# A change to a kernel

A Trainium2 kernel in raw Bass for eight cores. Each change is traced through the code before it is run; then its result is given, and at the end why.

## The inputs

From the reference program:

~~~python
D_MODEL = 1024
BATCH = 4
SEQ = 8192
DEPTH = 2
A_WIDTH = D_MODEL // 2
CONV_WIDTH = 3
B_WIDTH = D_MODEL // 2
POOL_WINDOWS = (2, 4, 8, 16)
B_GROUPS = len(POOL_WINDOWS)
B_GROUP_DIM = B_WIDTH // B_GROUPS
EVEN_IN = 4 * A_WIDTH + 2 * B_WIDTH
EVEN_MIX = A_WIDTH + B_WIDTH
C_WIDTH = D_MODEL
C_HEADS = 8
C_HEAD_DIM = C_WIDTH // C_HEADS
CHUNK = 128
ODD_IN = 3 * C_WIDTH
N_EVEN = (DEPTH + 1) // 2
N_ODD = DEPTH // 2
EPS = 1e-6
def setup_inputs(seed: int = 0) -> dict:
    key = jax.random.key(seed)
    ks = jax.random.split(key, 16)
    f32 = jnp.float32
    nrm = lambda k, shape, s: jax.random.normal(k, shape, f32) * s
    return {
        "x": nrm(ks[0], (BATCH, SEQ, D_MODEL), 1.0),
        "pre_norm": 1.0 + nrm(ks[1], (DEPTH, D_MODEL), 0.05),
        "post_norm": 1.0 + nrm(ks[2], (DEPTH, D_MODEL), 0.05),
        "even_w_in": nrm(ks[3], (N_EVEN, D_MODEL, EVEN_IN), D_MODEL ** -0.5),
        "even_conv_w": nrm(ks[4], (N_EVEN, CONV_WIDTH, A_WIDTH), CONV_WIDTH ** -0.5),
        "even_pool_w": nrm(ks[5], (N_EVEN, B_GROUPS, B_GROUP_DIM, B_GROUP_DIM), B_GROUP_DIM ** -0.5),
        "even_pool_scale": 1.0 + nrm(ks[6], (N_EVEN, B_WIDTH), 0.1),
        "even_w_out": nrm(ks[7], (N_EVEN, EVEN_MIX, D_MODEL), EVEN_MIX ** -0.5),
        "odd_w_in": nrm(ks[8], (N_ODD, D_MODEL, ODD_IN), D_MODEL ** -0.5),
        "odd_ln_g": 1.0 + nrm(ks[9], (N_ODD, C_WIDTH), 0.05),
        "odd_ln_b": nrm(ks[10], (N_ODD, C_WIDTH), 0.02),
        "odd_w_s": nrm(ks[11], (N_ODD, C_HEADS, CHUNK, CHUNK), CHUNK ** -0.5),
        "odd_b_s": 1.0 + nrm(ks[12], (N_ODD, C_HEADS, CHUNK), 0.1),
        "odd_w_out": nrm(ks[13], (N_ODD, C_WIDTH, D_MODEL), C_WIDTH ** -0.5),
    }
~~~

## The kernel

This version passes the check below. Parts that the changes do not touch are left out, as marked.

~~~python
import numpy as np
import concourse.bass as bass
import concourse.mybir as mybir
from concourse.bass_utils import run_bass_kernel_spmd
from contextlib import ExitStack
F32 = mybir.dt.float32
BF16 = mybir.dt.bfloat16
AF = mybir.ActivationFunctionType
ALU = mybir.AluOpType
NCORES = 8
D = 1024
T = 512
NT = 8
NB = 2 * NT
HAL = 16
EPS = 1e-6
RD = 1.0 / 32
NA = 112
NA2 = 256
RING = 6
NPE = 2
def layer_of(k):
    return 0 if k < NT else 1
def _order():
    st = [("ldp", 0, 0), ("ldp", 0, 1), ("ldp", 0, 2), ("ldp", 0, 3), ("ldp", -1, 0),
          ("w0", 0, 0), ("sq", 0, 0), ("var", 0, 0), ("sq", 0, 1), ("var", 0, 1), ("w0", 0, 1), ("w0", 0, 3), ("pre", 0, 0), ("pre", 0, 1),
          ("sq", 0, 2), ("var", 0, 2), ("tr", 0, 0), ("sq", 0, 3), ("var", 0, 3), ("tr", 0, 1), ("pre", 0, 2),
          ("pre", 0, 3), ("tr", 0, 2), ("tr", 0, 3), ("w0", 0, 4),
          ("sq", -1, 0), ("var", -1, 0), ("pre", -1, 0), ("wx", 0, 0), ("plw", 0, 0), ("w0", 0, 2), ("wx", 0, 1), ("w0", 0, 6), ("w0", 0, 7),
          ("w0", 0, 5), ("wx", 0, 2), ("w0", 0, 9), ("w0", 0, 10)]
    for k in range(NB):
        p, n = k - 1, k + 1
        last = n == NB
        def nxt(*kinds):
            return [] if last else [(kind, n, i) for kind, i in kinds]
        def prv(*kinds):
            return [] if p < 0 else [(kind, p, i) for kind, i in kinds]
# ... lines 38 to 49 left out
        def out(u):
            return prv(("out", u), ("pvar", u))
        if k == 0:
# ... lines 53 to 56 left out
            st += [("A", 0, 2), ("A", -1, 2), ("sq", 1, 0), ("var", 1, 0), ("conv", 0, 2), ("B", -1, 1), ("B", 0, 1)]
            st += [("sq", 1, 1), ("var", 1, 1), ("fold", 0, 2), ("pre", 1, 0), ("pre", 1, 1)]
            st += [("A", 0, 3), ("sq", 1, 2), ("var", 1, 2), ("A", -1, 3), ("tr", 1, 0), ("tr", 1, 1), ("B", -1, 2)]
            st += [("sq", 1, 3), ("var", 1, 3), ("pre", 1, 2), ("fold", 0, 3), ("pre", 1, 3), ("conv", 0, 3), ("B", 0, 2), ("tr", 1, 2)]
            st += [("tr", 1, 3), ("late", 0, 2), ("B", -1, 3), ("B", 0, 3)]
        elif k == 1:
# ... lines 63 to 65 left out
            st += [("pst", p, 1)] + mid2 + [("B", k, 1)] + nxt(("ssum", 0), ("var", 0), ("sq", 2))
            st += [("A", k, 2)] + nxt(("sq", 3), ("pre", 0), ("pre", 1)) + [("out", p, 2), ("pvar", p, 2), ("conv", k, 2)]
            st += [("pst", p, 2)] + mid3 + nxt(("tr", 0)) + [("B", k, 2)] + nxt(("ssum", 1), ("var", 1), ("tr", 1))
            st += [("A", k, 3)] + nxt(("pre", 2), ("pre", 3), ("tr", 2), ("tr", 3), ("gm", 0))
            st += [("out", p, 3), ("pvar", p, 3), ("conv", k, 3), ("pst", p, 3), ("B", k, 3)]
        elif layer_of(k) == 0:
# ... lines 72 to 74 left out
            st += prv(("pst", 0)) + mid1
            st += [("A", k, 1)] + nxt(("pre", 0), ("pre", 1)) + [("conv", k, 1)]
            st += prv(("out", 1), ("pvar", 1)) + nxt(("sq", 2)) + prv(("pst", 1)) + mid2
            if k == 2:
# ... lines 79 to 83 left out
            st += prv(("out", 2), ("pvar", 2)) + [("conv", k, 2)] + [("setup1", 2, 0), ("setup2", 2, 0)] * (k == 2)
            st += prv(("pst", 2)) + mid3 + nxt(("pre", 2), ("pre", 3)) + [("B", k, 2)]
            if k == NT - 1:
                st += [("wuz", k, h) for h in range(3, 6)]
# ... lines 88 to 93 left out
        elif k == NT:
# ... lines 95 to 100 left out
            st += [("S", k, 2), ("H", k, 2), ("yh", k, 2), ("wout1", k, 2)] + nxt(("ssum", 0), ("var", 0), ("sq", 3))
            st += [("out", p, 2), ("pvar", p, 2)] + nxt(("pre", 0), ("pre", 1)) + [("pst", p, 2)] + mid3 + [("wout1", k, 3)]
            st += [("S", k, 3), ("H", k, 3), ("yh", k, 3)] + nxt(("tr", 0), ("ssum", 1), ("var", 1))
            st += [("S", k, 4), ("H", k, 4), ("yh", k, 4)] + nxt(("tr", 1), ("pre", 2), ("pre", 3))
            st += [("S", k, 5), ("H", k, 5), ("yh", k, 5)] + nxt(("tr", 2))
            st += [("out", p, 3), ("pvar", p, 3)] + nxt(("tr", 3), ("gm", 0)) + [("pst", p, 3)]
            st += [("S", k, 6), ("H", k, 6), ("yh", k, 6)]
            st += [("S", k, 7), ("H", k, 7), ("yh", k, 7)]
        else:
# ... lines 110 to 113 left out
            st += [("V", k, 3), ("vn", k, 3)] + nxt(("ssum", 0), ("var", 0)) + [("out", p, 1), ("pvar", p, 1)]
            st += [("H", k, 0), ("pst", p, 1)] + mid2 + [("S", k, 0), ("yh", k, 0)] + nxt(("pre", 0))
            st += [("S", k, 1), ("H", k, 1), ("yh", k, 1)] + nxt(("pre", 1))
            st += [("S", k, 2), ("H", k, 2), ("yh", k, 2)] + nxt(("tr", 0), ("sq", 2))
            st += [("out", p, 2), ("pvar", p, 2)] + nxt(("tr", 1), ("sq", 3)) + [("pst", p, 2)] + mid3
            st += [("ldr", k, 2), ("ldr", k, 3)] * last
            st += [("S", k, 3), ("H", k, 3), ("yh", k, 3)] + nxt(("ssum", 1), ("var", 1))
            st += [("S", k, 4), ("H", k, 4), ("yh", k, 4)] + nxt(("pre", 2))
            st += [("S", k, 5), ("H", k, 5), ("yh", k, 5)] + nxt(("pre", 3), ("tr", 2))
            st += ([("out", p, 3), ("pvar", p, 3)] + nxt(("tr", 3), ("gm", 0)) + [("pst", p, 3)]) * (not last)
            st += [("S", k, 6), ("H", k, 6), ("yh", k, 6)]
# ... lines 125 to 130 left out
ORDER = _order()
def _numbered(kinds):
    return {s: n + 1 for n, s in enumerate(s for s in ORDER if s[0] in kinds)}
def build_nc():
    TOK = NT * T
# ... lines 136 to 153 left out
    with es:
        def sb(name, shape, dtype):
            return es.enter_context(nc.sbuf_tensor(name, shape, dtype))
        def ps(name, shape, dtype):
            return es.enter_context(nc.psum_tensor(name, shape, dtype))
        def sem(name):
            return es.enter_context(nc.semaphore(name))
# ... lines 161 to 182 left out
        cst = sb("cstA", [128, NA], F32)
# ... lines 184 to 191 left out
        psO = ps("psO", [128, D], F32)
        s_cst, s_blk, s_wst, s_bsb, s_plw = [
            sem(n) for n in ("cst_in", "blk_in", "wst_in", "bsb_in", "plw_in")]
        s_gpo = [sem(f"gpo{l}_in") for l in range(2)]
# ... lines 196 to 236 left out
        nSq, nVar, nPre, nTr, nA, nB, nV, nH, nS, nOut, nSt = [
            _numbered((kind,)) for kind in ("sq", "var", "pre", "tr", "A", "B", "V", "H", "S", "out", "st")]
        realA = {s: n + 1 for n, s in enumerate(s for s in ORDER if s[0] == "A" and s[1] >= 0)}
        realB = {s: n + 1 for n, s in enumerate(s for s in ORDER if s[0] == "B" and s[1] >= 0)}
# ... lines 241 to 256 left out
        def bank(s, part):
            n = number[s, part] % 6
            return psG[n // 2][:, (n % 2) * 512:(n % 2 + 1) * 512]
# ... lines 260 to 271 left out
        def pso(k, u):
            return psO[:, :] if k < NB - 1 or u == 3 else psG[u][:, :]
        @block.sync
        def _(e):
            def ring_free(s):
                n = use[s] - RING
                if n < 0:
                    return
                kind, k, u = uses[n]
                if kind == "ldp":
                    e.wait_ge(a_xs, nPre["pre", k, u])
                    if k < 1:
                        e.wait_ge(d_xs, nPre["pre", k, u])
                else:
                    e.wait_ge(*stored["st", k, u])
            for s in ORDER:
                kind, k, u = s
                if kind in ("ldp", "ldr"):
                    ti = max(k, 0) % NT
                    rows = HAL if k < 0 else 128
                    src = xh_d if k < 0 else (x_d if layer_of(k) == 0 else x1_d)[ti * T + u * 128:ti * T + u * 128 + 128, :]
                    ring_free(s)
                    if layer_of(k) == 1:
                        e.wait_ge(*stored["st", k - NT, u])
                    if s == ("ldp", 1, 0):
                        e.wait_ge(s_w0[6], 16)
                    if s == ("ldp", 1, 2):
                        e.wait_ge(s_w0[9], 16)
                    if parts_of(s) == 1:
                        e.dma_start(out=row(kind, k, u)[0:rows, :], in_=src).then_inc(loaded(kind, k, u)[0], 16)
                    else:
                        for a in range(4):
                            e.dma_start(out=row(kind, k, u)[32 * a:32 * a + 32, :].rearrange("j (g e) -> j g e", g=4),
                                        in_=src[:, 256 * a:256 * a + 256].rearrange("(g j) e -> j g e", j=32)
                                        ).then_inc(loaded(kind, k, u)[0], 16)
                    if s == ("ldp", 0, 1):
                        e.dma_start(out=cst[:, :], in_=cst_d[:, :]).then_inc(s_cst, 16)
                    if s == ("ldp", 1, 3):
                        e.dma_start(out=cst2[:, :], in_=cst2_d[:, :]).then_inc(s_blk, 16)
                        e.wait_ge(s_wo0[1], 16)
                        e.dma_start(out=gpo[:, 0, :], in_=gpo_d[:, 0:D]).then_inc(s_gpo[0], 16)
                    if s == ("ldp", 3, 3):
                        e.dma_start(out=gpo[:, 1, :], in_=gpo_d[:, D:2 * D]).then_inc(s_gpo[1], 16)
                    if s == ("ldp", 2, 3):
                        e.dma_start(out=wm, in_=wst_d[:, :]).then_inc(s_wst, 16)
                        e.dma_start(out=cterm[:, :, :], in_=bsb_d.rearrange("p (h t) -> p h t", h=8)).then_inc(s_bsb, 16)
                elif kind == "st":
                    ti = k % NT
                    dst = (x1_d if layer_of(k) == 0 else out_d)[ti * T + u * 128:ti * T + u * 128 + 128, :]
                    if k < NB - 1:
                        e.wait_ge(g_add, nOut["out", k, u])
                    elif u == 3:
                        for eh in range(2):
                            e.wait_ge(d_to, nOut["out", k, u] + eh)
                            e.dma_start(out=dst[:, eh * 512:(eh + 1) * 512],
                                        in_=row("ldr", k, u)[:, eh * 512:(eh + 1) * 512]).then_inc(stored[s][0], 16)
                        continue
                    else:
                        e.wait_ge(d_to, nOut["out", k, u])
                    e.dma_start(out=dst, in_=row("ldr", k, u)[:, :]).then_inc(stored[s][0], 16)
            for r in range(RING):
                e.wait_ge(s_st[r], 16 * out_of[r])
        @block.tensor
        def _(e):
            def bank_free(s, part):
                n = number[s, part] - 6
                if n >= 0:
                    released(*units[n])
            def released(q, part):
                if part == "ha" or part == "gc":
                    e.wait_ge(d_h, nA[q])
                elif part == "xa":
                    e.wait_ge(a_xa, nA[q])
                elif part == "za":
                    e.wait_ge(a_za, realA[q])
                elif part == "gb":
                    e.wait_ge(d_g, realA[q])
                elif part == "xp":
                    e.wait_ge(a_xp, nB[q])
                elif part == "zp":
                    e.wait_ge(a_zp, realB[q])
                elif part == "f0":
                    e.wait_ge(a_fold, 2 * q[2] + 1)
                elif part == "f1":
                    e.wait_ge(a_fold, 2 * q[2] + 2)
                elif part == "v0":
                    e.wait_ge(a_vn, 2 * nV[q] - 1)
                elif part == "v1":
                    e.wait_ge(a_vn, 2 * nV[q])
                elif part == "z":
                    e.wait_ge(a_zh, nH[q])
                elif part == "u":
                    e.wait_ge(d_uz, nH[q])
                elif part == "s":
                    e.wait_ge(d_sv, nS[q])
                elif part == "t":
                    e.wait_ge(d_hT, nHT[q])
                elif part == "q":
                    e.wait_ge(d_var, nSum1["var", q[1], q[2]])
                elif part == "r0":
                    e.wait_ge(s_cterm, 4)
                elif part == "r1":
                    e.wait_ge(s_cterm, 8)
            def chunk(slot, dst, rhs, ready=None):
                for dk in range(8):
                    if ready is not None:
                        rows_ready(ready, dk)
                    i = e.matmul(out=dst, lhsT=Win[:, slot, dk, :], rhs=rhs[:, dk, :], start=(dk == 0), stop=(dk == 7))
                return i
            def first_half(pair):
                e.wait_ge(d_hT, nHT["tr", 0, 1])
                e.wait_ge(s_w0[pair], 16)
                for i in (2 * pair, 2 * pair + 1):
                    part = parts["A"][i]
                    bank_free(("A", 0, 0), part)
                    chunk(i, bank(("A", 0, 0), part)[:, 0:256], hT[0][:, :, 0:256])
            def rows_ready(k, dk):
                if k >= NPE:
                    e.wait_ge(d_gm, 8 * (k - NPE) + dk + 1)
                elif dk == 0:
                    e.wait_ge(d_hT, nHT["tr", k, 3] - (k == 0))
                elif dk == 4 and k == 0:
                    e.wait_ge(d_hT, nHT["tr", 0, 3])
            def warm(n):
                for _ in range(n):
                    e.matmul(out=psO[:, 0:512], lhsT=vbuf[:, 0, 0:128], rhs=vbuf[:, 0, 0:512], start=True, stop=True)
            e.wait_ge(s_warm, 1)
            for s in ORDER:
                kind, k, j = s
                if kind == "tr" and k < NPE:
                    if k == 0:
                        warm((14, 4, 4, 0)[j])
                    if k == 0 and j == 3:
                        first_half(0)
                    if k == 0 and j == 0:
                        e.wait_ge(s_ident, 1)
                    rows = HAL if k < 0 else 128
                    xi = xs[(nXs["sq", k, j] - 1) % 4]
                    dst = bank(s, "t").bitcast(BF16)
                    e.wait_ge(a_xs, nPre["pre", k, j])
                    if k < 1:
                        e.wait_ge(d_xs, nPre["pre", k, j])
                    bank_free(s, "t")
                    for dk in range(8):
                        i = e.transpose(out=dst[:, dk * 128:dk * 128 + rows], in_=xi[0:rows, dk * 128:(dk + 1) * 128],
                                        identity=identb[0:rows, 0:rows])
                    i.then_inc(p_tr, 1)
                    if k == 0 and j == 3:
                        warm(4)
                        first_half(1)
                elif kind in ("A", "B") and k < 0:
                    e.wait_ge(d_hT, nHT["tr", -1, 0])
                    if kind == "A":
                        bank_free(s, "ha")
                        e.wait_ge(s_w0[3 * j], 16)
                        chunk(6 * j, bank(s, "ha")[:, 0:HAL], hTh)
                        chunk(6 * j + 1, bank(s, "ha")[:, HAL:2 * HAL], hTh).then_inc(p_ch, 1)
                    else:
                        bank_free(s, "xp")
                        e.wait_ge(a_fold, 2 * j + 2)
                        chunk(6 * j + 4, bank(s, "xp")[:, 0:HAL], hTh).then_inc(p_ch, 1)
                elif kind in ("A", "B"):
                    if s == ("A", 0, 0):
                        for i, part in enumerate(parts["A"]):
                            chunk(i, bank(s, part)[:, 256:512], hT[0][:, :, 256:512],
                                  0 if i == 0 else None).then_inc(p_ch, 1)
                        continue
                    for i, part in enumerate(parts[kind]):
                        if k == 0 and i % 2 == 0:
                            e.wait_ge(s_w0[3 * j + (2 if kind == "B" else i // 2)], 16)
                        bank_free(s, part)
                        chunk(6 * j + (4 if kind == "B" else 0) + i, bank(s, part), hT[par(k)],
                              k if s == ("A", k, 0) and i == 0 else None).then_inc(p_ch, 1)
                elif kind == "ssum":
                    if k == NPE and j == 0:
                        e.wait_ge(s_blk, 16)
                    e.wait_ge(a_sq, nSq["sq", k, 2 * j + 1])
                    bank_free(s, "q")
                    e.matmul(out=bank(s, "q")[:, 0:8], lhsT=blk, rhs=c_ss(k, 8 * j, 8 * j + 8), start=True,
                             stop=True).then_inc(p_ss, 1)
                elif kind == "fold":
                    e.wait_ge(s_plw, 16)
                    e.wait_ge(s_wxp[j], 16)
                    for dk in range(8):
                        part = f"f{dk // 4}"
                        if dk % 4 == 0:
                            bank_free(s, part)
                        i = e.matmul(out=bank(s, part)[:, dk % 4 * 128:dk % 4 * 128 + 128],
                                     lhsT=wxp[:, j, dk * 128:(dk + 1) * 128], rhs=plw[:, j, :], start=True, stop=True)
                        if dk % 4 == 3:
                            i.then_inc(p_fold, 1)
                elif kind == "V":
                    if nV[s] == 1:
                        e.wait_ge(s_wv, 64)
                    for eh in range(2):
                        part = f"v{eh}"
                        bank_free(s, part)
                        for dk in range(8):
                            if j == 0 and eh == 0:
                                rows_ready(k, dk)
                            i = e.matmul(out=bank(s, part), lhsT=hT[par(k)][:, dk, j * 128:(j + 1) * 128],
                                         rhs=Wv[:, dk, eh * 512:(eh + 1) * 512], start=(dk == 0), stop=(dk == 7))
                        i.then_inc(p_v, 1)
                elif kind == "H":
                    if k == NT:
                        e.wait_ge(s_wz[j], 16)
                    for i, part in enumerate(("z", "u")):
                        bank_free(s, part)
                        chunk(2 * j + i, bank(s, part), hT[par(k)]).then_inc(p_ch, 1)
                elif kind == "S":
                    bank_free(s, "s")
                    e.wait_ge(a_vn, 2 * nV["V", k, 3])
                    for tt in range(4):
                        i = e.matmul(out=bank(s, "s")[:, tt * 128:(tt + 1) * 128],
                                     lhsT=vbuf[:, tt, j * 128:(j + 1) * 128], rhs=wsT[:, j, :], start=True, stop=True)
                    i.then_inc(p_sv, 1)
                elif kind == "setup1":
                    e.wait_ge(s_ones, 1)
                    e.wait_ge(s_masked, 1)
                    for half in range(2):
                        bank_free(s, f"r{half}")
                        e.matmul(out=bank(s, f"r{half}"), lhsT=onesf[:, :], rhs=wm[:, half * 512:(half + 1) * 512],
                                 start=True, stop=True).then_inc(s_rows, 1)
                elif kind == "out":
                    l = layer_of(k)
                    if k == NB - 1 and j < 3:
                        for b in (2 * j, 2 * j + 1):
                            released(*units[max(n for n in range(len(units)) if n % 6 == b)])
                    elif nOut[s] > 1:
                        e.wait_ge(d_to, nOut["out", NB - 2, 3] if k == NB - 1 else nOut[s] - 1)
                    if l == 0:
                        e.wait_ge(g_ya, realA["A", k, 3])
                        e.wait_ge(d_yb, realB["B", k, 3])
                    else:
                        e.wait_ge(g_yh, nH["H", k, 7])
                    if k in (0, NT):
                        for q in range(4) if l == 0 else ():
                            e.wait_ge(s_wo0[q], 16)
                        if l == 1:
                            e.wait_ge(s_wo1, 64)
                    for eh in range(2):
                        for ck in range(8):
                            i = e.matmul(out=pso(k, j)[:, eh * 512:(eh + 1) * 512],
                                         lhsT=yT[par(k)][:, ck, j * 128:(j + 1) * 128],
                                         rhs=Wout[l][:, ck, eh * 512:(eh + 1) * 512], start=(ck == 0), stop=(ck == 7))
                        if eh == 1 or s == ("out", NB - 1, 3):
                            i.then_inc(p_out, 1)
        @block.scalar
        def _(e):
            e.wait_ge(s_zero, 1)
            e.activation(out=small[:, 281:282], in_=small[:, 280:281], func=AF.Square).then_inc(a_table, 1)
            for s in ORDER:
                kind, k, j = s
                if kind == "sq":
                    rows = HAL if k < 0 else 128
                    e.wait_ge(*loaded("ldp", k, j))
                    q = next((q for q in nXs if nXs[q] == nXs[s] - 4), None)
                    if q is not None and q[1] < NPE:
                        e.wait_ge(p_tr, nTr["tr", q[1], q[2]])
                    elif q is not None:
                        e.wait_ge(d_tr, nTr["tr", q[1], q[2]] - 4 * NPE - 1)
                    if k >= NPE:
                        for g in range(4):
                            i = e.activation(out=xs[(nXs[s] - 1) % 4][:, g * 256:(g + 1) * 256],
                                             in_=row("ldp", k, j)[:, g * 256:(g + 1) * 256], func=AF.Square,
                                             scale=RD, accum_out=c_ss(k, 4 * j + g, 4 * j + g + 1))
                        i.then_inc(a_sq, 1)
                        continue
                    e.activation(out=xs[(nXs[s] - 1) % 4][0:rows, :], in_=row("ldp", k, j)[0:rows, :], func=AF.Square,
                                 scale=RD, accum_out=c_ss(k, j, j + 1)[0:rows, :]).then_inc(a_sq, 1)
                elif kind == "pre":
                    rows = HAL if k < 0 else 128
                    e.wait_ge(g_r, nVar[var_of(k, j)])
                    xi = xs[(nXs["sq", k, j] - 1) % 4]
                    if k >= NPE:
                        for g in range(4):
                            i = e.activation(out=xi.rearrange("p (c g i) -> p c g i", c=8, g=4)[:, :, g, :],
                                             in_=row("ldp", k, j)[:, g * 256:(g + 1) * 256].rearrange(
                                                 "p (c i) -> p c i", c=8),
                                             func=AF.Copy, scale=c_r(k, 4 * j + g, 4 * j + g + 1))
                        i.then_inc(a_xs, 1)
                        continue
                    h = 2 if k < 1 else 4
                    e.activation(out=xi.rearrange("p (c a i) -> p a c i", c=8, a=4)[0:rows, 0:h],
                                 in_=row("ldp", k, j).rearrange("p (a c i) -> p a c i", a=4, c=8)[0:rows, 0:h],
                                 func=AF.Copy, scale=c_r(k, j, j + 1)[0:rows, :]).then_inc(a_xs, 1)
                elif kind == "fold":
                    for half in range(2):
                        e.wait_ge(p_fold, 2 * j + 1 + half)
                        e.activation(out=Win[:, 6 * j + 4, 4 * half:4 * half + 4, :].rearrange("p k n -> p (k n)"),
                                     in_=bank(s, f"f{half}"), func=AF.Copy).then_inc(a_fold, 1)
                elif kind == "A" and k < 0:
                    e.wait_ge(p_ch, nCh[s, "ha"])
                    if nA[s] > 2:
                        e.wait_ge(d_h, nA[s] - 2)
                    e.activation(out=tmpa[nA[s] % 2][:, 0:2], in_=bank(s, "ha")[:, HAL - 2:HAL],
                                 func=AF.Copy).then_inc(a_xa, 1)
                elif kind == "A":
                    e.wait_ge(p_ch, nCh[s, "xa"])
                    if nA[s] > 2:
                        e.wait_ge(d_h, nA[s] - 2)
                    e.activation(out=tmpa[nA[s] % 2][:, :], in_=bank(s, "xa"), func=AF.Copy).then_inc(a_xa, 1)
                    e.wait_ge(p_ch, nCh[s, "za"])
                    if realA[s] > 2:
                        e.wait_ge(g_ya, realA[s] - 2)
                    e.activation(out=tmps[realA[s] % 2][:, :], in_=bank(s, "za"), func=AF.Silu).then_inc(a_za, 1)
                elif kind == "B" and k < 0:
                    e.wait_ge(p_ch, nCh[s, "xp"])
                    e.activation(out=xpbuf[j][:, 0:HAL], in_=bank(s, "xp")[:, 0:HAL], func=AF.Copy).then_inc(a_xp, 1)
                elif kind == "B":
                    e.wait_ge(p_ch, nCh[s, "xp"])
                    if k > 0:
                        e.wait_ge(d_xh, realB["B", k - 1, j])
                    e.activation(out=xpbuf[j][:, HAL:HAL + T], in_=bank(s, "xp"), func=AF.Copy).then_inc(a_xp, 1)
                    e.wait_ge(p_ch, nCh[s, "zp"])
                    if realB[s] > 2:
                        e.wait_ge(d_yb, realB[s] - 2)
                    e.activation(out=tmpz[realB[s] % 2][:, :], in_=bank(s, "zp"), func=AF.Silu).then_inc(a_zp, 1)
                elif kind == "vn":
                    e.wait_ge(d_nm, nV["V", k, j])
                    if k > NT:
                        e.wait_ge(p_sv, nS["S", k - 1, 7])
                    for eh in range(2):
                        e.activation(out=vbuf[:, j, eh * 512:(eh + 1) * 512], in_=bank(("V", k, j), f"v{eh}"),
                                     func=AF.Identity, bias=c_ln(k, j, 16, 17),
                                     scale=c_ln(k, j, 15, 16)).then_inc(a_vn, 1)
                elif kind == "H":
                    e.wait_ge(p_ch, nCh[s, "z"])
                    if nH[s] > 2:
                        e.wait_ge(g_yh, nH[s] - 2)
                    else:
                        e.wait_ge(g_ya, len(realA))
                    e.activation(out=tmph[nH[s] % 2][:, :], in_=bank(s, "z"), func=AF.Silu).then_inc(a_zh, 1)
                elif kind == "out":
                    e.wait_ge(p_out, nOut[s])
                    if k == NB - 1 and j == 3:
                        for eh in range(2):
                            e.wait_ge(p_out, nOut[s] + eh)
                            e.activation(out=vbuf[:, j, eh * 512:(eh + 1) * 512],
                                         in_=pso(k, j)[:, eh * 512:(eh + 1) * 512], func=AF.Square,
                                         scale=RD, accum_out=c_pss(k, j + eh)).then_inc(a_po, 1)
                        continue
                    if k == NB - 1:
                        e.activation(out=vbuf[:, j, :], in_=pso(k, j), func=AF.Square,
                                     scale=RD, accum_out=c_pss(k, j)).then_inc(a_po, 1)
                        continue
                    if nOut[s] > 2:
                        e.wait_ge(g_add, nOut[s] - 2)
                    e.activation(out=tmpo[nOut[s] % 2][:, :], in_=pso(k, j), func=AF.Square,
                                 scale=RD, accum_out=c_pss(k, j)).then_inc(a_po, 1)
        @block.vector
        def _(e):
            nSum = 0
            for s in ORDER:
                kind, k, j = s
                l = layer_of(k)
                if s == ("B", 0, 2):
                    continue
                if kind == "late":
                    kind, s = "B", ("B", k, j)
                if kind == "var" and k >= NPE:
                    lo, hi = vcols(k, j)
                    e.wait_ge(p_ss, 2 * (k - NPE) + j + 1)
                    e.tensor_scalar(out=c_var(k, lo, hi), in0=bank(("ssum", k, j), "q")[:, 0:8], scalar1=EPS,
                                    scalar2=None, op0=ALU.add).then_inc(d_var, 1)
                elif kind == "pre" and k < 1:
                    rows = HAL if k < 0 else 128
                    xi = xs[(nXs["sq", k, j] - 1) % 4]
                    e.wait_ge(g_r, nVar[var_of(k, j)])
                    e.tensor_scalar(out=xi.rearrange("p (c a i) -> p a c i", c=8, a=4)[0:rows, 2:4],
                                    in0=row("ldp", k, j).rearrange("p (a c i) -> p a c i", a=4, c=8)[0:rows, 2:4],
                                    scalar1=c_r(k, j, j + 1)[0:rows, :], scalar2=None, op0=ALU.mult).then_inc(d_xs, 1)
                    if s == ("pre", 0, 0):
                        e.wait_ge(s_cst, 16)
                        e.wait_ge(s_zero, 1)
                        e.reciprocal(out=small[:, 282:346], in_=cst[:, 48:112]).then_inc(s_rcnt, 1)
                elif kind == "tr" and k >= NPE:
                    e.wait_ge(a_xs, nPre["pre", k, j])
                    if k >= 2 and j == 0:
                        e.wait_ge(p_ch, last_chunk[k - 2])
                    e.transpose(out=hT[par(k)][:, :, j * 128:(j + 1) * 128],
                                in_=xs[(nXs["sq", k, j] - 1) % 4].rearrange("p (c t) -> p c t", c=8)).then_inc(d_tr, 1)
                elif kind == "gm":
                    e.wait_ge(d_tr, 4 * (k - NPE + 1))
                    for c in range(8):
                        e.tensor_scalar(out=hT[par(k)][:, c, :], in0=hT[par(k)][:, c, :],
                                        scalar1=cst[:, l * 8 + c:l * 8 + c + 1], scalar2=None,
                                        op0=ALU.mult).then_inc(d_gm, 1)
                elif kind == "tr":
                    rows = HAL if k < 0 else 128
                    dst = hTh[:, :, :] if k < 0 else hT[par(k)][:, :, j * 128:j * 128 + rows]
                    e.wait_ge(p_tr, nTr[s])
                    src = bank(s, "t").bitcast(BF16)
                    if s == ("tr", 0, 3):
                        for c in (0, 4):
                            e.tensor_tensor(out=dst[:, c:c + 4, :],
                                            in0=src.rearrange("p (k t) -> p k t", k=8)[:, c:c + 4, 0:rows],
                                            in1=cst[:, l * 8 + c:l * 8 + c + 4].unsqueeze(2).to_broadcast([128, 4, rows]),
                                            op=ALU.mult).then_inc(d_hT, 1)
                        continue
                    e.tensor_tensor(out=dst, in0=src.rearrange("p (k t) -> p k t", k=8)[:, :, 0:rows],
                                    in1=cst[:, l * 8:(l + 1) * 8].unsqueeze(2).to_broadcast([128, 8, rows]),
                                    op=ALU.mult).then_inc(d_hT, 1)
                elif kind == "A" and k < 0:
                    e.wait_ge(a_xa, nA[s])
                    e.tensor_tensor(out=hbuf[j][:, 0:2], in0=bank(s, "ha")[:, 2 * HAL - 2:2 * HAL],
                                    in1=tmpa[nA[s] % 2][:, 0:2], op=ALU.mult).then_inc(d_h, 1)
                elif kind == "A":
                    b = realA[s] % 2
                    e.wait_ge(a_xa, nA[s])
                    e.wait_ge(p_ch, nCh[s, "gc"])
                    if k > 0:
                        e.wait_ge(g_c0, realA["A", k - 1, j])
                        e.wait_ge(d_c2, realA["A", k - 1, j])
                        e.wait_ge(d_halo, realA["A", k - 1, j])
                    e.tensor_tensor(out=hbuf[j][:, 2:2 + T], in0=bank(s, "gc"), in1=tmpa[nA[s] % 2][:, :],
                                    op=ALU.mult).then_inc(d_h, 1)
                    e.wait_ge(a_za, realA[s])
                    e.wait_ge(p_ch, nCh[s, "gb"])
                    e.tensor_tensor(out=tmps[b][:, :], in0=bank(s, "gb"), in1=tmps[b][:, :],
                                    op=ALU.mult).then_inc(d_g, 1)
                elif kind == "conv":
                    a = ("A", k, j)
                    b = realA[a] % 2
                    e.wait_ge(g_c0, realA[a])
                    e.wait_ge(d_h, nA[a] if k > 0 else max(nA[a], nA["A", -1, j]))
                    e.scalar_tensor_tensor(out=tmpc[b][:, :], in0=hbuf[j][:, 1:1 + T], scalar=cwc(j, 1),
                                           in1=tmpc[b][:, :], op0=ALU.mult, op1=ALU.add).then_inc(d_c1, 1)
                    e.wait_ge(d_c1, realA[a])
                    e.scalar_tensor_tensor(out=tmpc[b][:, :], in0=hbuf[j][:, 2:2 + T], scalar=cwc(j, 2),
                                           in1=tmpc[b][:, :], op0=ALU.mult, op1=ALU.add).then_inc(d_c2, 1)
                    e.tensor_copy(out=hbuf[j][:, 0:2], in_=hbuf[j][:, T:T + 2]).then_inc(d_halo, 1)
                elif kind == "B" and k >= 0:
                    w = 16 >> j
                    b = realB[s] % 2
                    src, ws, n = xpbuf[j], 1, 0
                    e.wait_ge(a_xp, nB[s])
                    if realB[s] > 1:
                        e.wait_ge(d_xh, realB[s] - 1)
                        e.wait_ge(d_yb, realB[s] - 1)
                    while ws < w:
                        lo, hi = HAL - (w - 2 * ws), HAL + T
                        dst = tmpw[n % 2]
                        if n:
                            e.wait_ge(d_sum, nSum)
                        e.tensor_tensor(out=dst[:, lo:hi], in0=src[:, lo:hi], in1=src[:, lo - ws:hi - ws],
                                        op=ALU.add).then_inc(d_sum, 1)
                        nSum += 1
                        src, ws, n = dst, 2 * ws, n + 1
                    e.wait_ge(d_sum, nSum)
                    pooled = tmpw[n % 2][:, HAL:HAL + T]
                    e.scalar_tensor_tensor(out=pooled, in0=src[:, HAL:HAL + T], scalar=1.0 / w,
                                           in1=xpbuf[j][:, HAL:HAL + T], op0=ALU.mult,
                                           op1=ALU.subtract).then_inc(d_pool, 1)
                    if k == 0:
                        t16 = edge[:, j * HAL:(j + 1) * HAL]
                        e.wait_ge(s_rcnt, 1)
                        e.tensor_tensor(out=t16, in0=src[:, HAL:2 * HAL], in1=rcnt(j), op=ALU.mult).then_inc(d_edge, 1)
                        e.wait_ge(d_edge, 2 * j + 1)
                        e.wait_ge(d_pool, realB[s])
                        e.tensor_tensor(out=pooled[:, 0:HAL], in0=t16, in1=xpbuf[j][:, HAL:2 * HAL],
                                        op=ALU.subtract).then_inc(d_edge, 1)
                        e.wait_ge(d_edge, 2 * j + 2)
                    e.tensor_copy(out=xpbuf[j][:, 0:HAL], in_=xpbuf[j][:, T:T + HAL]).then_inc(d_xh, 1)
                    e.wait_ge(a_zp, realB[s])
                    e.wait_ge(d_pool, realB[s])
                    if k >= 2:
                        e.wait_ge(p_out, nOut["out", k - 2, 3])
                    e.scalar_tensor_tensor(out=yT[par(k)][:, 7 - j, :], in0=pooled, scalar=pscl(j), in1=tmpz[b][:, :],
                                           op0=ALU.mult, op1=ALU.mult).then_inc(d_yb, 1)
                elif kind == "V":
                    for eh in range(2):
                        e.wait_ge(p_v, 2 * nV[s] - 1 + eh)
                        e.bn_stats(out=c_ln(k, j, eh * 6, eh * 6 + 6), in_=bank(s, f"v{eh}")).then_inc(d_bn, 1)
                    e.wait_ge(d_bn, 2 * nV[s])
                    e.bn_aggr(out=c_ln(k, j, 12, 14), in_=c_ln(k, j, 0, 12)).then_inc(d_agg, 1)
                    e.wait_ge(d_agg, nV[s])
                    e.tensor_scalar(out=c_ln(k, j, 14, 15), in0=c_ln(k, j, 13, 14), scalar1=EPS, scalar2=None,
                                    op0=ALU.add).then_inc(d_lnv, 1)
                elif kind == "vn":
                    e.wait_ge(g_lr, nV["V", k, j])
                    e.scalar_tensor_tensor(out=c_ln(k, j, 16, 17), in0=c_ln(k, j, 12, 13), scalar=-1.0,
                                           in1=c_ln(k, j, 15, 16), op0=ALU.mult, op1=ALU.mult).then_inc(d_nm, 1)
                elif kind == "H":
                    b = nH[s] % 2
                    e.wait_ge(p_ch, nCh[s, "u"])
                    e.wait_ge(a_zh, nH[s])
                    e.tensor_tensor(out=tmph[b][:, :], in0=bank(s, "u"), in1=tmph[b][:, :],
                                    op=ALU.mult).then_inc(d_uz, 1)
                elif kind == "S":
                    b = nS[s] % 2
                    e.wait_ge(p_sv, nS[s])
                    if nS[s] == 1:
                        e.wait_ge(s_cterm, 8)
                    if nS[s] > 2:
                        e.wait_ge(g_yh, nS[s] - 2)
                    e.scalar_tensor_tensor(out=tmpv[b][:, :].rearrange("p (c t) -> p c t", c=4),
                                           in0=bank(s, "s").rearrange("p (c t) -> p c t", c=4), scalar=lngc(j),
                                           in1=cterm[:, j, :].unsqueeze(1).to_broadcast([128, 4, 128]), op0=ALU.mult,
                                           op1=ALU.add).then_inc(d_sv, 1)
                elif kind == "mask":
                    wmh = wm.rearrange("p (h t) -> p h t", h=8)
                    e.wait_ge(s_blk, 16)
                    e.wait_ge(s_wst, 16)
                    e.tensor_tensor(out=wmh, in0=wmh, in1=maskv.unsqueeze(1).to_broadcast([128, 8, 128]),
                                    op=ALU.mult).then_inc(s_masked, 1)
                    e.wait_ge(s_masked, 1)
                    e.tensor_copy(out=wsT[:, :, :], in_=wmh).then_inc(s_masked, 1)
                elif kind == "setup2":
                    e.wait_ge(s_bsb, 16)
                    for h in range(8):
                        e.wait_ge(s_rows, 1 + h // 4)
                        rs = bank(("setup1", 2, 0), f"r{h // 4}")
                        e.scalar_tensor_tensor(out=cterm[:, h, :], in0=rs[:, (h % 4) * 128:(h % 4 + 1) * 128],
                                               scalar=lnbc(h), in1=cterm[:, h, :], op0=ALU.mult,
                                               op1=ALU.add).then_inc(s_cterm, 1)
                elif kind == "pvar" and k == NB - 1 and j == 3:
                    n = nOut["out", k, j]
                    tmp = tmpo[n % 2]
                    x_in = row("ldr", k, j)
                    half = lambda eh: slice(eh * 512, (eh + 1) * 512)
                    e.wait_ge(d_to, n - 2)
                    for eh in range(2):
# ... lines 795 to 942 left out
def _host_consts2():
    c = np.zeros((128, NA2), np.float32)
    s = np.arange(128)
    c[:, 0:128] = (s[:, None] <= s[None, :]).astype(np.float32)
    c[:, 128:256] = (s[:, None] % 32 == s[None, :] % 32).astype(np.float32)
    return c
def _chunks(w, order):
    c = w.reshape(8, 128, w.shape[1] // 128, 128).transpose(2, 1, 0, 3)
    return np.ascontiguousarray(c[order])
PLACES = np.arange(D).reshape(4, 8, 32).transpose(1, 0, 2).reshape(D)
_NC_CACHE = {}
def kernel(**inputs):
# ... lines 955 to 959 left out
    TOK = NT * T
# ... lines 961 to 990 left out
~~~

## The check

Each version is built for the chip and then run in the instruction-level simulator with its race detector on. The run must end, and the outputs must be finite and agree with the reference within bounds. A version can fail by a data race, a semaphore race, a deadlock, NaN or inf, wrong values, a read of memory that it has not written, or a refusal by the build. The simulator fills memory that was never written with NaN and refuses most reads of bytes that still belong to an earlier tile.

## Change 1, to the kernel above

~~~diff
--- before.py
+++ after.py
@@ -400,8 +400,8 @@
                 kind, k, j = s
                 if kind == "tr" and k < NPE:
                     if k == 0:
-                        warm((14, 4, 4, 0)[j])
-                    if k == 0 and j == 3:
+                        warm((14, 0, 4, 0)[j])
+                    if k == 0 and j == 2:
                         first_half(0)
                     if k == 0 and j == 0:
                         e.wait_ge(s_ident, 1)
@@ -641,8 +641,7 @@
                     e.tensor_scalar(out=xi.rearrange("p (c a i) -> p a c i", c=8, a=4)[0:rows, 2:4],
                                     in0=row("ldp", k, j).rearrange("p (a c i) -> p a c i", a=4, c=8)[0:rows, 2:4],
                                     scalar1=c_r(k, j, j + 1)[0:rows, :], scalar2=None, op0=ALU.mult).then_inc(d_xs, 1)
-                    if s == ("pre", 0, 0):
-                        e.wait_ge(s_cst, 16)
+                    if s == ("pre", 0, 3):
                         e.wait_ge(s_zero, 1)
                         e.reciprocal(out=small[:, 282:346], in_=cst[:, 48:112]).then_inc(s_rcnt, 1)
                 elif kind == "tr" and k >= NPE:
@@ -661,6 +660,8 @@
                     rows = HAL if k < 0 else 128
                     dst = hTh[:, :, :] if k < 0 else hT[par(k)][:, :, j * 128:j * 128 + rows]
                     e.wait_ge(p_tr, nTr[s])
+                    if s == ("tr", 0, 0):
+                        e.wait_ge(s_cst, 16)
                     src = bank(s, "t").bitcast(BF16)
                     if s == ("tr", 0, 3):
                         for c in (0, 4):
~~~

### Trace

1. The diff, hunk by hunk.
 - Tensor queue: the `warm` counts become (14, 0, 4, 0), and `first_half(0)` moves from the `tr` step j=3 to j=2. This touches `psO`, the banks of `("A", 0, 0)` parts 0 and 1, `hT[0]`, `Win`, and waits on `d_hT` and `s_w0[0]`.
 - Vector queue, `pre`: the `s_cst` wait is dropped, and the `s_zero` wait with the reciprocal into `small[:, 282:346]` moves from `("pre", 0, 0)` to `("pre", 0, 3)`.
 - Vector queue, `tr`: a wait for `s_cst` >= 16 is added at `("tr", 0, 0)`.

2. Warm counts. `warm(0)` emits nothing. The j=1 step loses four matmuls into `psO[:, 0:512]`. They read `vbuf`, carry no increment, and their result is used nowhere printed; the `out` groups begin with `start=(ck == 0)`. No semaphore count depends on them. Harmless.

3. Does `first_half(0)` read columns of `hT[0]` already written? `chunk(i, ..., hT[0][:, :, 0:256])` needs tokens 0 to 255, which are tr j=0 and j=1. The function waits `e.wait_ge(d_hT, nHT["tr", 0, 1])`. Vector meets `tr` in the order (0,0), (0,1), (0,2), (0,3), with one increment each for the first two, so the value is 2. The columns written by j=2 and j=3 are 256 to 511, which this call does not touch. Closed by that wait.

4. Can that wait now block itself? At j=2 the tensor queue has already issued the transposes of j=0 and j=1, each with `i.then_inc(p_tr, 1)`. Vector needs `p_tr` 1 and 2, `s_cst` 16, and its earlier `pre` steps. The order there is pre 0, pre 1, tr 0, tr 1, pre 2, pre 3, tr 2. Nothing up to tr 1 needs the third transpose. Scalar's `pre` and the first four `sq` steps do not wait on `p_tr`; `sq` for -1 is the fifth and needs only the first transpose. No cycle through those engines.

5. `s_w0[0]`: its step `("w0", 0, 0)` stands before `("sq", 0, 0)` in the order. The issuing code is left out. The wait was already made before the j=3 transposes, and the step's position precedes every `tr`, so no printed dependence on the third transpose appears.

6. Bank numbering is in left-out lines. Could `bank_free(("A", 0, 0), part)` wait for the release of tr 2, which now comes later? Take the transposes as units 0 to 3. In the earlier program `first_half(1)` stands after tr 3 but before tr -1, so part 3 may wait at most for tr 3: its number is at most 9. With the four parts consecutive, parts 0 and 1 are at most 6 and 7, so they release at most tr 0 and tr 1, meaning `d_hT` 1 and 2. Step 3's wait already covers both. If the numbers are 4 and 5, n is negative and no wait is made. Numbers 0 to 7 also give parts 0 and 1 banks different from tr 2 and tr 3.

7. PSUM state. Cols 0:256 form a closed group with start and stop; the later `[:, 256:512]` group starts afresh in the same bank. The Trainium skill's PSUM page says `first_mm` clears bits and not data, so the earlier half survives. Vector may be reading a transpose bank then, but a different one, or one released by `d_hT`. The tensor writes themselves keep issue order.

8. The moved `s_cst` wait. Vector work between pre 0 and tr 0 is pre 1, which reads `row`, `c_r` and writes `xs`; no `cst`. The first vector reader is `in1=cst[:, l * 8:(l + 1) * 8]` at tr 0, directly behind the new wait. The DMA is issued after `("ldp", 0, 1)`, with no ring wait for those early uses, so 16 arrives.

9. The reciprocal at pre 3 reads `cst[:, 48:112]`. Is its input still ordered? The queue passed `s_cst` at tr 0, two `tr` and one `pre` earlier, so yes. `s_zero` keeps its wait just ahead of the write. Its result is read in `B` with k=0, behind `e.wait_ge(s_rcnt, 1)`; every such `B` comes after pre 3 on this same queue. `("pre", 0, 3)` occurs once, so `s_rcnt` is raised once.

10. Does another vector step lose `s_zero`? pre 1 and pre 2 wait `g_r`, which follows scalar's `sq`, and scalar opens with `e.wait_ge(s_zero, 1)`. Readers of `cst` on the left-out gpsimd queue cannot be checked in full; the convolution's `d_h` still follows tr 0.

11. Weighing: no fault found. The riskiest access is the early matmul into the A banks, ordered by `e.wait_ge(d_hT, nHT["tr", 0, 1])`; what remains open is the hidden bank table, bounded in step 6. The forecast is that the version passes.

Verdict before the run: it passes the check (chance of passing: 92 in 100).

### Result

The version passed the check. It also gave the right result on a Trainium2 chip.

## Why change 1 passed

A near version failed with a data race:

~~~text
RaceCondition: Single-core race (core 0)
READ(cstA) without proper synchronization with prior op WRITE(cstA) that updates cst_in to 16, but this READ only waited on cst_in >= 0. The prior op is SDMA packets on HWDGE queue of SP (qSPDynamicHW) engines 0,1,2,3,4,5,6,7,8,9,10,11,12,13,14,15 (#2 on engine 0).
Prior Instruction I-48 :  SP DMACopy out=[dt.float32@cstA_set:[[112, 128], [1, 112]]] in=[dt.float32@cst_set:[[112, 128], [1, 112]]] queue=qSPDynamicHW mode=Copy oob_is_err=True cce_op=AluOpType.bypass single_packet=False ant_dge_precooked=True  update:S[cst_in]+=16
[cut]
~~~

From that version to this one:

~~~diff
--- before.py
+++ after.py
@@ -643,5 +643,4 @@
                                     scalar1=c_r(k, j, j + 1)[0:rows, :], scalar2=None, op0=ALU.mult).then_inc(d_xs, 1)
                     if s == ("pre", 0, 3):
-                        e.wait_ge(s_cst, 16)
                         e.wait_ge(s_zero, 1)
                         e.reciprocal(out=small[:, 282:346], in_=cst[:, 48:112]).then_inc(s_rcnt, 1)
@@ -662,4 +661,6 @@
                     dst = hTh[:, :, :] if k < 0 else hT[par(k)][:, :, j * 128:j * 128 + rows]
                     e.wait_ge(p_tr, nTr[s])
+                    if s == ("tr", 0, 0):
+                        e.wait_ge(s_cst, 16)
                     src = bank(s, "t").bitcast(BF16)
                     if s == ("tr", 0, 3):
~~~

The easiest place to break is the ordering of `cst` reads on the vector queue. Before the change, `("pre", 0, 0)` held `e.wait_ge(s_cst, 16)`, ahead of every vector read of `cst`. The printed order on that queue is pre 0, pre 1, tr 0, tr 1, pre 2, pre 3, tr 2.

The first vector reader is tr 0, through `in1=cst[:, l * 8:(l + 1) * 8]`. The new wait under `if s == ("tr", 0, 0):` stands just before it. The reciprocal at pre 3 comes later on the same queue, so the same wait covers it.

The near version kept the wait only at pre 3, after tr 0 and tr 1 had read `cst`. Its message says the read "only waited on cst_in >= 0" against the SP DMA that writes `cstA` and raises `cst_in` to 16. The printed part of the message does not name the reader. The two versions differ only in where the vector queue waits for `s_cst`, and the printed reads of `cst` on that queue ahead of pre 3 are those of tr 0 and tr 1, so tr 0 is the first one left without the wait.

The Trainium skill's page "DMA: Bandwidth & Descriptors" says that only the full DMA increment of 16 shows that the data has landed; the near version waited for it only after its first read.

Of `hT[0]`, the earlier `first_half(0)` reads only `hT[0][:, :, 0:256]`, and `e.wait_ge(d_hT, nHT["tr", 0, 1])` orders that.

The trace in hindsight. The forecast was right. Step 8 decided it: tr 0 is the first vector reader of `cst` and the wait stands directly before it; step 9 rightly carries that wait on to the reciprocal. Step 6 rests on a bound for the left-out unit numbering and on the guess that the transposes are units 0 to 3; step 5 rests on the left-out issuer of `s_w0`, and step 10 on the left-out gpsimd queue and the source of `g_r`. The passing run shows no deadlock and no detected race from these in this version, but does not confirm the assumed numbers.

To carry over. When a wait for a constant's DMA moves along a queue, list every reader of that buffer on the queue in issue order and check that the wait precedes the first one, not only the reader it used to stand beside.
